# A change to a kernel

A Trainium2 kernel in raw Bass. Each change is traced through the code before it is run; then its result is given, and at the end why.

## The inputs

From the reference program:

~~~python
D_MODEL = 1024
BATCH = 1
SEQ = 256
DEPTH = 2
PL_DIM = 256
N_EVEN = (DEPTH + 1) // 2
N_ODD = DEPTH // 2
CONV_A_WIDTH = D_MODEL
CONV_A_KERNEL = 3
GDN_HEADS = 8
GDN_HEAD_DIM = 128
GDN_WIDTH = GDN_HEADS * GDN_HEAD_DIM
GDN_CONV_KERNEL = 4
GDN_CHUNK = 64
HGRN_HEAD_DIM = 128
HGRN_WIDTH = 2 * D_MODEL
HGRN_HEADS = HGRN_WIDTH // HGRN_HEAD_DIM
HGRN_CHUNK = 32
EVEN_IN = 4 * CONV_A_WIDTH + 4 * GDN_WIDTH + 2 * GDN_HEADS
EVEN_MIX = CONV_A_WIDTH + GDN_WIDTH
ODD_IN = 4 * HGRN_WIDTH
ODD_MIX = HGRN_WIDTH
DEEPNORM_ALPHA = (2.0 * DEPTH) ** 0.25
DEEPNORM_BETA = (8.0 * DEPTH) ** -0.25
NORM_EPS = 1e-5
DEPTH_2 = 1
N_MIXERS = 3
RMS_EPS = 1e-6
BLOCK = 128
NEG = -1e30
SWA_HEAD_DIM = 64
SWA_HEADS = D_MODEL // SWA_HEAD_DIM
SWA_KV_HEADS = SWA_HEADS // 8
SWA_GROUP = SWA_HEADS // SWA_KV_HEADS
WINDOW = 128
SB_HEAD_DIM = 64
SB_HEADS = D_MODEL // SB_HEAD_DIM
RET_QK_DIM = 256
RET_HEADS = D_MODEL // RET_QK_DIM
RET_V_DIM = 2 * RET_QK_DIM
D_FF = 4 * D_MODEL
def setup_inputs(seed=0):
    out = dict(first_inputs(seed))
    for name, value in second_inputs(seed + 1).items():
        if name != "x":
            out[name + "_2"] = value
    return out
def setup_inputs(seed=0):
    import zlib
    import numpy as np
    out = dict(_drawn_inputs(seed))
    spreads = {}
    factors = {'gdn_norm_g': 8.0,
     'lower_bounds': 8.0,
     'hgrn_norm_g': 8.0,
     'attn_norm_2': 6.432,
     'mlp_norm_2': 9.416,
     'final_norm_2': 8.113,
     'swa_sinks_2': 8.0}
    for name, (base, spread) in spreads.items():
        noise = np.random.default_rng([zlib.crc32(name.encode()), seed]).standard_normal(out[name].shape)
        drawn = base * np.exp(spread * noise) if base else spread * noise
        out[name] = __import__('jax').numpy.asarray(drawn.astype(out[name].dtype))
    for name, factor in factors.items():
        out[name] = (out[name] * factor).astype(out[name].dtype)
    return out
~~~

## The kernel

This version passes the check below. Parts that the changes do not touch are left out, as marked.

~~~python
from contextlib import ExitStack
import concourse.bass as bass
from concourse import mybir
F32 = mybir.dt.float32
F32R = mybir.dt.float32r
I32 = mybir.dt.int32
ALU = mybir.AluOpType
ACT = mybir.ActivationFunctionType
AX_X = mybir.AxisListType.X
P = 128
T = 256
NT = T // P
D = 1024
KT = D // P
# ... lines 15 to 29 left out
LEVELS = [1, 2, 4, 8, 16, 32, 64]
# ... lines 31 to 35 left out
TABLE = TAIL + KT * 16
C_ID, C_UPTO, C_AFTER, C_ONES = 0, P, 2 * P, 3 * P
C_NEG = 4 * P
C_NEG1T = C_NEG + 6 * 64
# ... lines 40 to 42 left out
C_ALL = C_DIST + 3 * P + 1
# ... lines 44 to 62 left out
        first = [(name, c, 0, half) for c in range(2) for half in range(2)]
# ... lines 64 to 77 left out
for _n, (_name, _i, _g, _half) in enumerate(LOADS):
# ... lines 79 to 102 left out
    BEFORE[_g] = _used[PAIR[_g]]
    _used[PAIR[_g]] += 1
    _last = PAIR[_g]
# ... lines 106 to 113 stand in the diff
def pe_step(half, s, g):
    return half * len(PE_STEPS) + PE_STEPS.index((s, g)) + 1
def dve_step(half, s, g):
    return half * len(DVE_STEPS) + DVE_STEPS.index((s, g)) + 1
# ... lines 118 to 121 left out
def build(nc, a, units, x_turned, p_turned, table, consts, out):
    with ExitStack() as ctx:
        def sem(name):
            return ctx.enter_context(nc.semaphore(name))
        def sb(name, shape, dt=F32, stack=ctx):
            return stack.enter_context(nc.sbuf_tensor(name, shape, dt))
# ... lines 128 to 130 left out
        con = sb("con", [P, C_ALL])
        columns = sb("columns", [P, TABLE])
        colA = columns[:, 0:STACK_A]
        colB = columns[:, STACK_A:STACK_A + STACK_B]
        gate_rows = columns[:, GATE_ROWS:GATE_ROWS + 2 * GH].rearrange("p (r h) -> p r h", r=2)
        sink_row = columns[:, SINKS:SINKS + AH]
        tail_w = columns[:, TAIL:TABLE].rearrange("p (k c) -> p k c", k=KT)
# ... lines 138 to 143 left out
        ctx.enter_context(nc.sbuf_tensor("quarter_ahead", [P, (192 - used) % 256 // 4], F32))
        x_hi = sb("x_hi", [P, KT, T], F32R)
        x_lo = sb("x_lo", [P, KT, T], F32R)
        rsum = sb("rsum", [P, 2, 4])
        ctx.enter_context(nc.sbuf_tensor("in_step", [P, 8], F32))
# ... lines 149 to 157 left out
        yb_hi = sb("yb_hi", [P, GH, T], F32R)
        yb_lo = sb("yb_lo", [P, GH, T], F32R)
        ident = con[:, C_ID:C_ID + P]
# ... lines 161 to 168 stand in the diff
        nslope = con[:, C_DIST + 3 * P:C_DIST + 3 * P + 1]
        with ExitStack() as ph:
            vT = sb("vT", [P, GH, T], stack=ph)
# ... lines 172 to 180 left out
            EL = sb("EL", [P, 2, 4 * P], stack=ph)
            AT = sb("AT", [P, 2, 4 * P], stack=ph)
            LT = sb("LT", [P, 2, 4 * P], stack=ph)
            XN = sb("XN", [P, 2, 4 * P], stack=ph)
            XT = sb("XT", [P, 2, 4 * P], stack=ph)
# ... lines 186 to 188 left out
            o_gated = (KX[:, 0, :], XT[:, 1, :])
# ... lines 190 to 225 left out
        low_banks = ctx.enter_context(nc.psum_tensor("bank01", [P, 1024], F32))
        SB = [low_banks[:, 0:512], low_banks[:, 512:1024]]
# ... lines 228 to 241 left out
        consts_loaded = sem("consts_loaded")
# ... lines 243 to 271 left out
        h_copied = sem("h_copied")
        ya_u = sem("ya_u")
        ya_tap = sem("ya_tap")
# ... lines 275 to 280 stand in the diff
        gdn_exp = sem("gdn_exp")
        gdn_squares = sem("gdn_squares")
        gdn_level = sem("gdn_level")
# ... lines 284 to 352 left out
        vec_chain, act_chain = sem("vec_chain"), sem("act_chain")
# ... lines 354 to 363 left out
        block = ctx.enter_context(nc.Block())
        @block.sync
        def _(sp):
# ... lines 367 to 371 left out
            for u in range(1, SPLITS):
# ... lines 373 to 380 left out
                if u == 2:
                    sp.dma_start(columns[:, :], table).then_inc(columns_loaded, 16)
                if u == 3:
                    sp.dma_start(con[:, 0:C_NEG], consts[:, 0:C_NEG]).then_inc(rest_loaded, 16)
# ... lines 385 to 424 left out
        def _(pe):
# ... lines 426 to 563 left out
            def gd_dense(n):
# ... lines 565 to 571 left out
                wide_unit(half, pair_of(group, p)[1 if part in ("gd_q", "gd_z") else 0], x_hi, x_lo).then_inc(split_used, 1)
# ... lines 573 to 586 left out
            def unit(g_buf, u):
                return g_buf[:, u * P:(u + 1) * P]
            def block(g_buf, u, b, first=0):
                return g_buf[64 * b:64 * b + 64, first + u * 64:first + (u + 1) * 64]
            def even_odd(ap, s, which):
                return ap.rearrange("p (m t r) -> p m t r", t=2, r=s)[:, :, which, :]
            def crossed(g, s, h, b):
                pair, side = h // 2, h % 2
# ... lines 595 to 601 stand in the diff
                    pe.wait_ge(gdn_vector, dve_step(half, s - 1, g))
# ... lines 603 to 609 stand in the diff
                        continue
                    A, B = SB[2 * g], SB[2 * g + 1]
                    tok = slice(g * P, (g + 1) * P)
# ... lines 613 to 619 left out
                    elif s == 1:
                        pe.wait_ge(conv_silu, 3 * (2 * half + 1) + 2)
                        pe.wait_ge(gdn_vector, dve_step(half, 0, g))
                    elif s == 3:
                        pe.wait_ge(conv_silu, 3 * (2 * half + 2))
                        pe.wait_ge(gdn_vector, dve_step(half, 2, g))
                    elif s < 17:
                        pe.wait_ge(gdn_vector, dve_step(half, s - 1, g))
                    elif s == 17:
                        pe.wait_ge(gdn_vector, dve_step(half, 16, 0))
                    elif s == 18:
                        pe.wait_ge(gdn_vector, dve_step(half, 17, 0))
                    elif s == 19:
# ... lines 633 to 635 left out
                    for u, h in enumerate(heads):
                        o = slice(u * P, (u + 1) * P)
                        if s == 0:
                            pe.matmul(A[:, o], upto, unit(GAF[:, g, :], u), start=True, stop=True)
                            last = pe.matmul(B[:, o], unit(GAF[:, g, :], u), upto, start=True, stop=True)
                        elif s == 1:
                            pe.matmul(A[:, o], kT[:, h, tok], kT[:, h, tok], start=True, stop=True)
                            last = pe.matmul(B[:, o], kT[:, h, tok], qT[:, h, tok], start=True, stop=True)
                        elif s == 2:
                            last = pe.transpose(A[:, o], unit(EL[:, g, :], u), ident)
                            if g == 1:
                                last = pe.matmul(B[:, o], gt[:, 5, 1, h:h + 1].broadcast_to([P, P]), upto, start=True, stop=True)
                        elif s == 3:
                            pe.transpose(A[:, o], kT[:, h, tok], ident)
                            last = pe.transpose(B[:, o], vT[:, h, tok], ident)
# ... lines 651 to 664 stand in the diff
                        elif s == 16 and g == 0:
                            last = pe.matmul(A[:, o], unit(XT[:, 0, :], u), unit(VB[:, 0, :], u), start=True, stop=True)
                        elif s == 16:
                            last = pe.matmul(A[:, o], unit(KX[:, 1, :], u), unit(XT[:, 1, :], u), start=True, stop=True)
                        elif s == 17:
                            last = pe.matmul(B[:, o], unit(KX[:, 0, :], u), unit(XN[:, 0, :], u), start=True, stop=True)
                        elif s == 18:
                            pe.matmul(A[:, o], unit(XT[:, 1, :], u), unit(VB[:, 1, :], u), start=True, stop=False)
                            last = pe.matmul(A[:, o], unit(LT[:, 1, :], u), unit(LT[:, 0, :], u), start=False, stop=True)
                    if s == 14:
                        last.then_inc(gdn_level, 1)
                        for u in range(4):
                            for b in range(2):
                                last = pe.matmul(block(B, u, b), block(XN[:, g, :], u, b), ident64[64 * b:64 * b + 64, :], start=True, stop=True)
                    if s == 19:
                        for j in range(2):
                            u = 2 * g + j
                            pe.matmul(A[:, j * T:j * T + P], unit(XN[:, 0, :], u), unit(AT[:, 0, :], u), start=True, stop=True)
                            pe.matmul(A[:, j * T + P:(j + 1) * T], unit(LT[:, 0, :], u), unit(QD, u), start=True, stop=False)
                            last = pe.matmul(A[:, j * T + P:(j + 1) * T], unit(XN[:, 1, :], u), unit(AT[:, 1, :], u), start=False, stop=True)
                    if s == 20:
                        last = pe.matmul(B[:, :], ones, EL[:, g, :], start=True, stop=True)
                    last.then_inc(gdn_products, 1)
# ... lines 688 to 830 left out
            def q_unit(quarter, half):
# ... lines 832 to 839 left out
                wide_unit(half, bank, x_hi, x_lo).then_inc(split_used, 1)
# ... lines 841 to 893 left out
            first = at["unit"]
            at["unit"] += 4
            for t, c, q in ((0, 0, 2), (1, 0, 2), (0, 0, 3), (1, 0, 3), (0, 1, 2), (0, 1, 3), (1, 1, 2), (1, 1, 3)):
# ... lines 897 to 900 left out
                elif q == 3:
# ... lines 902 to 908 left out
            for c in range(8):
                for q in range(4):
                    if c == 0:
                        pe.wait_ge(mlp_ready, 2 * (q // 2) + 2)
                    dense_feature("up", c, q, x_hi, x_lo)
                    if c == 0 and q == 0:
                        mlp_transposes(1, 1)
# ... lines 916 to 921 stand in the diff
                ah, al = act_tiles(ch)
                wh, wl = unit_ready(u)
                for kk in range(SPLK):
# ... lines 925 to 936 left out
            first = at["unit"]
# ... lines 938 to 958 left out
        def _(act):
            raised = {}
            at = {"unit": 0}
            def link(ins, sem_=act_chain):
                ins.then_inc(sem_, 1)
                settle(sem_)
            def settle(sem_):
                raised[id(sem_)] = raised.get(id(sem_), 0) + 1
                act.wait_ge(sem_, raised[id(sem_)])
# ... lines 968 to 971 left out
            def split_until(end):
                while at["unit"] < min(end, SPLITS):
# ... lines 974 to 979 left out
                    act.activation(whi[:, u % NSPL, first:], unit_slot(u)[:, first:], ACT.Copy).then_inc(hi_done, 1)
# ... lines 981 to 986 left out
            def x_high(b):
                act.activation(x_hi[:, 2 * b:2 * b + 2, :], x_first[:, 2 * b:2 * b + 2, :], ACT.Copy).then_inc(xhi_done, 1)
                settle(xhi_done)
            def take_p(layer):
                act.wait_ge(p_loaded, 16 * (layer + 1))
                act.activation(p_hi[:, :, :], ptk[:, :, :], ACT.Copy).then_inc(p_hi_done, 1)
                settle(p_hi_done)
            def load_rows(layer):
                act.dma_start(ptk[:, :, :], p_turned[layer]).then_inc(p_loaded, 16)
                act.dma_start(gb[:, 0, :], a["ln_g"][layer:layer + 1, :].broadcast_to([P, D])).then_inc(norm_rows, 16)
                act.dma_start(gb[:, 1, :], a["ln_b"][layer:layer + 1, :].broadcast_to([P, D])).then_inc(norm_rows, 16)
# ... lines 998 to 1007 left out
            act.activation(whi[:, 0, 0:SPLK * COLS // 2], unit_slot(0)[:, 0:SPLK * COLS // 2], ACT.Copy).then_inc(first_hi, 1)
# ... lines 1009 to 1015 left out
            def gates():
                act.wait_ge(tail_turned, 1)
                act.activation(gt[:, 0:2, :, :].rearrange("p s t h -> p t s h"),
                    SB[1][:, T:T + 32].rearrange("p (t s h) -> p t s h", t=2, s=2), ACT.Copy).then_inc(tail_copied, 1)
# ... lines 1020 to 1064 left out
            def gdn(half, s):
                for g in range(2):
                    A, B = SB[2 * g], SB[2 * g + 1]
                    if s == 0:
                        act.wait_ge(gdn_products, pe_step(half, 0, g))
                        link(act.activation(A[:, :], A[:, :], ACT.Exp))
                        act.activation(B[:, :], B[:, :], ACT.Exp).then_inc(gdn_exp, 1)
                        settle(gdn_exp)
                    if s == 2 and g == 1:
                        act.wait_ge(gdn_products, pe_step(half, 2, 1))
                        act.activation(B[:, :], B[:, :], ACT.Exp).then_inc(gdn_exp, 1)
                        settle(gdn_exp)
                    if s == 18:
                        act.wait_ge(gdn_vector, dve_step(half, 17, 0))
                        hh = 4 * half + 2 * g
                        link(act.activation(B[:, :].rearrange("p (h t) -> p h t", h=2), qT[:, hh:hh + 2, :], ACT.Square,
                                            scale=(EPS * P * Q_SPREAD) ** 0.5))
                    if s == 19:
                        act.wait_ge(gdn_products, pe_step(half, 19, g))
                        act.activation(EL[:, g, :], A[:, :], ACT.Square).then_inc(gdn_squares, 1)
                        settle(gdn_squares)
                    if s == 20:
                        act.wait_ge(gdn_products, pe_step(half, 20, g))
                        link(act.activation(B[:, :], B[:, :], ACT.Ln, scale=1.0 / P, bias=EPS * Q_SPREAD * 1e-6))
                        act.activation(B[:, :], B[:, :], ACT.Exp, scale=-0.5).then_inc(gdn_rstd, 1)
                        settle(gdn_rstd)
                if s == 20:
                    for g in range(2):
                        act.wait_ge(gdn_vector, dve_step(half, 20, g))
                        hh = 4 * half + 2 * g
                        act.activation(yb_hi[:, hh:hh + 2, :], VB[:, g, :].rearrange("p (h t) -> p h t", h=2), ACT.Copy).then_inc(gdn_hi, 1)
                        settle(gdn_hi)
            def ya(j):
                group_ready("hcbz", j)
                bank = pair_of("hcbz", j)
                if j > 0:
                    act.wait_ge(ya_u, j)
                act.activation(hs[:, :], bank[0][:, 0:T], ACT.Copy).then_inc(h_copied, 1)
# ... lines 1103 to 1108 stand in the diff
                    act.wait_ge(ya_done, j)
                w = CONV_A + 2 * 8 + j
                act.activation(yf[:, :], pair_of("hcbz", j)[0][:, T:2 * T], ACT.Identity, scale=colB[:, w:w + 1]).then_inc(ya_tap, 1)
                settle(ya_tap)
            def ya_high(j):
                act.wait_ge(ya_done, j + 1)
                act.activation(ya_hi[:, j, :], pair_of("hcbz", j)[1][:, 0:T], ACT.Copy).then_inc(ya_hi_done, 1)
                settle(ya_hi_done)
            for n in range(GD_STEPS):
# ... lines 1118 to 1131 left out
                if n == 8:
                    act.dma_start(con[:, C_NEG:C_PICK], consts[:, C_NEG:C_PICK]).then_inc(consts_loaded, 16)
                if n == 40:
                    act.dma_start(con[:, C_PICK:], consts[:, C_PICK:]).then_inc(consts_loaded, 16)
                if n == 7:
                    act.activation(tail_hi[:, :, :], tail_w[:, :, :], ACT.Copy).then_inc(tail_split, 1)
                    settle(tail_split)
                if n == 9:
                    act.wait_ge(tail_out, 1)
                    act.activation(hs[0:16, :], SB[1][0:16, 0:T], ACT.Copy).then_inc(tail_rows, 1)
# ... lines 1142 to 1147 stand in the diff
                        ya(j)
                    if r == 5:
                        ya_first(j)
# ... lines 1151 to 1155 left out
                if n + 1 in GDN_FIRST:
                    tables(LOG_TABLES)
                    if n + 1 == GDN_FIRST[0]:
                        act.wait_ge(gate_sums, 1)
# ... lines 1160 to 1165 stand in the diff
                        settle(lb_exp)
                if n in GDN_AT:
# ... lines 1168 to 1174 stand in the diff
                act.wait_ge(ln_mean, 2 * layer + t + 1)
                link(act.activation(mv[:, t, 2:3], mv[:, t, 1:2], ACT.Ln, bias=EPS))
                act.activation(mv[:, t, 2:3], mv[:, t, 2:3], ACT.Exp, scale=-0.5).then_inc(ln_rstd, 1)
                settle(ln_rstd)
            def ln_high(layer, t):
                for c in range(2):
                    act.wait_ge(ln_turned, part_count(layer, t, c))
                    act.activation(ya_hi[:, 4 * c:4 * c + 4, t * P:(t + 1) * P], pair_of(OUT[layer], c)[t][:, :].rearrange("p (k t) -> p k t", k=4),
                        ACT.Copy).then_inc(ln_hi, 1)
# ... lines 1184 to 1194 left out
            def x2_high(layer, c, t):
# ... lines 1196 to 1200 left out
                act.activation(x_hi[:, 4 * c:4 * c + 4, tok], bank[:, :].rearrange("p (k t) -> p k t", k=4), ACT.Copy).then_inc(x2_hi, 1)
# ... lines 1202 to 1247 left out
            def hg_move(p, n):
# ... lines 1249 to 1252 left out
                act.activation(ranked(p, n + 1)[:, :, :, 0:s], hw[:, n % 2, :].rearrange("p (m b c) -> p m b c", b=2, c=8 * s)[:, :, :, 0:s],
                               ACT.Copy).then_inc(hg_moved, 1)
                settle(hg_moved)
            def hg_value(p):
# ... lines 1257 to 1259 left out
                act.activation(vtok[:, p % 2, :], pair_of("vz", p)[0][:, :], ACT.Copy).then_inc(hg_v, 1)
# ... lines 1261 to 1268 left out
            def hg_squares(p):
# ... lines 1270 to 1276 left out
                act.activation(sq_hi[:, :], sqo[:, :], ACT.Copy).then_inc(hg_sq_high, 1)
# ... lines 1278 to 1285 left out
            def hg_high(p):
                act.wait_ge(hg_y, p + 1)
                hi = (ya_hi, yb_hi)[p // 4]
                act.activation(hi[:, 2 * (p % 4):2 * (p % 4) + 2, :], SB[3][:, :].rearrange("p (h t) -> p h t", h=2), ACT.Copy).then_inc(hg_hi, 1)
# ... lines 1290 to 1319 left out
            act.dma_start(gb[:, 0, :], a["final_norm_2"].rearrange("(o n) -> o n", o=1).broadcast_to([P, D])).then_inc(norm_rows, 16)
            split_until(ATT_FIRST + 6 + AHEAD)
            def sinks(t):
                rows = lg[:, t % 3, :].rearrange("p (h c) -> p h c", h=2)[:, :, P:2 * P + 2:P + 1]
                act.activation(rows, sink_row[:, 2 * t:2 * t + 2].unsqueeze(2).broadcast_to([P, 2, 2]), ACT.Copy, scale=-1.0).then_inc(att_sink, 1)
# ... lines 1325 to 1327 left out
            for t in range(11):
# ... lines 1329 to 1340 left out
                if t >= 3:
                    act.wait_ge(att_o, t - 2)
                    act.activation(ya_hi[:, t - 3, :], SB[(t - 3) % 2][:, 0:T], ACT.Copy).then_inc(att_hi, 1)
# ... lines 1344 to 1346 left out
            def mlp_high(c, t):
                act.wait_ge(mlp_gained, 2 * c + t + 1)
                bank, tok = pair_of("o_att", c)[t], slice(t * P, (t + 1) * P)
                act.activation(x_hi[:, 4 * c:4 * c + 4, tok], bank[:, :].rearrange("p (k t) -> p k t", k=4), ACT.Copy).then_inc(mlp_hi, 1)
# ... lines 1351 to 1360 left out
            for c in range(8):
                split_until(FIRST_SPLIT[("up", c, 0)] + 4 + AHEAD)
                bank = pair_of("up", c)
                for b in range(2):
                    act.wait_ge(relu_done, 2 * c + b + 1)
                    link(act.activation(bank[b][:, :], bank[b][:, :], ACT.Square))
                    act.activation(act_tiles(c)[0][:, 2 * b:2 * b + 2, :], bank[b][:, :].rearrange("p (k t) -> p k t", k=2), ACT.Copy).then_inc(a_hi_done, 1)
# ... lines 1368 to 1379 left out
        def _(vec):
            raised = {}
            def link(ins, sem_=vec_chain):
                ins.then_inc(sem_, 1)
                settle(sem_)
            def settle(sem_):
                raised[id(sem_)] = raised.get(id(sem_), 0) + 1
                vec.wait_ge(sem_, raised[id(sem_)])
# ... lines 1388 to 1394 left out
            def x_low(b):
                vec.wait_ge(xhi_done, b + 1)
                two = slice(2 * b, 2 * b + 2)
                vec.tensor_tensor(x_lo[:, two, :], x_first[:, two, :], x_hi[:, two, :].bitcast(F32), ALU.subtract).then_inc(x_ready, 1)
# ... lines 1399 to 1416 left out
            def gates():
# ... lines 1418 to 1426 left out
                vec.scalar_tensor_tensor(gt[:, 5, :, :], gt[:, 5, :, :], -1.0,
                    gate_rows[:, 0, :].unsqueeze(1).broadcast_to([P, NT, GH]), ALU.mult, ALU.mult).then_inc(gates_ready, 1)
# ... lines 1429 to 1431 left out
            def four(ap):
                return ap.rearrange("p (u c) -> p u c", u=4)
# ... lines 1434 to 1468 left out
            def gate_factors(half):
                hh = slice(4 * half, 4 * half + 4)
                vec.wait_ge(k_norms, half + 1)
                link(vec.tensor_tensor(gt[:, 3, :, hh], gt[:, 2, :, hh], kn[:, 2, :, hh], ALU.mult))
                link(vec.tensor_tensor(gt[:, 8, :, hh], gt[:, 2, :, hh], kn[:, 3, :, hh], ALU.mult))
                link(vec.tensor_tensor(gt[:, 7, 1, hh], gt[:, 6, 1, hh], gt[:, 8, 1, hh], ALU.mult))
            def all64(m, rows=slice(0, P)):
                return m[rows].unsqueeze(1).broadcast_to([rows.stop - rows.start, 4, 64])
            def blocks(ap, first=0):
                return ap[:, first:first + 256].rearrange("p (u c) -> p u c", u=4)
            def banks(g):
                return (low_banks, high_banks)[g][:, :].rearrange("p (d c) -> p d c", d=2)
            def columns(ap, s, which):
                return ap.rearrange("p (n t r) -> p n t r", t=2, r=s)[:, :, which, :]
            def gdn(half, s):
                for g in range(2):
                    if (s, g) not in DVE_STEPS:
                        continue
                    if s == 14:
                        vec.wait_ge(gdn_level, 2 * half + g + 1)
                    else:
                        vec.wait_ge(gdn_products, pe_step(half, s, g))
                    A, B = SB[2 * g], SB[2 * g + 1]
                    if s == 0:
                        vec.wait_ge(gdn_exp, 3 * half + g + 1)
                        link(vec.tensor_tensor(four(EL[:, g, :]), four(A[:, :]), heads(g, 8, half), ALU.mult))
# ... lines 1495 to 1501 stand in the diff
                        if g == 1:
                            vec.wait_ge(gdn_exp, 3 * half + 3)
                            link(vec.tensor_tensor(four(QD), qT[:, 4 * half:4 * half + 4, P:T], four(B[:, :]), ALU.mult))
                        upper, lower = slice(0, 64), slice(64, P)
                        link(vec.tensor_copy(LT[upper, g, :].rearrange("p (h u c) -> p h u c", h=2, u=4),
# ... lines 1507 to 1517 stand in the diff
                        vec.tensor_tensor(four(VB[:, g, :]), four(B[:, :]), heads(g, 3, half), ALU.mult).then_inc(gdn_vector, 1)
                        settle(gdn_vector)
                    elif s == 15:
                        vec.tensor_copy(four(XT[0:64, g, :])[:, :, 64:P], blocks(B[0:64, :])).then_inc(gdn_vector, 1)
# ... lines 1522 to 1558 stand in the diff
                    elif s == 16:
                        vec.tensor_scalar(LT[:, 1, :], A[:, :], -1.0, None, ALU.mult).then_inc(gdn_vector, 1)
                        settle(gdn_vector)
                    elif s == 17:
                        vec.tensor_copy(LT[:, 0, :], B[:, :]).then_inc(gdn_vector, 1)
                        settle(gdn_vector)
                    elif s == 18:
                        vec.tensor_copy(XN[:, 1, :], A[:, :]).then_inc(gdn_vector, 1)
                        settle(gdn_vector)
                    elif s == 19:
                        vec.wait_ge(gdn_squares, 2 * half + g + 1)
                        link(vec.tensor_tensor(EL[:, g, :], B[:, :], EL[:, g, :], ALU.add), gdn_both)
                        vec.wait_ge(z_gain, 2 * half + g + 1)
                        hh = 4 * half + 2 * g
                        vec.scalar_tensor_tensor(o_gated[g].rearrange("p (h t) -> p h t", h=2), A[:, :].rearrange("p (h t) -> p h t", h=2),
                            colB[:, GDNG:GDNG + 1], szb[:, hh:hh + 2, :], ALU.mult, ALU.mult).then_inc(gdn_vector, 1)
                        settle(gdn_vector)
                    elif s == 20:
                        vec.wait_ge(gdn_rstd, 2 * half + g + 1)
                        vec.tensor_tensor(VB[:, g, :], B[:, :], o_gated[g], ALU.mult).then_inc(gdn_vector, 1)
# ... lines 1579 to 1606 left out
            for n in range(GD_STEPS):
                if n == GDN_FIRST[0]:
                    vec.wait_ge(consts_loaded, 16)
# ... lines 1610 to 1616 left out
                if n == GDN_FIRST[0] + 8:
                    gate_products(1)
                if n == GDN_FIRST[0] + 16:
                    bound_parts()
                if n == GDN_FIRST[1] + 8:
                    bounds()
                for p in range(GH // 2):
                    r = n - 8 * p
                    if r == 6:
                        take_k_sums(p)
                    if 2 <= r < 8:
# ... lines 1628 to 1633 stand in the diff
                        ya(j)
                    if r == 5:
# ... lines 1636 to 1646 stand in the diff
                vec.tensor_tensor(p_lo[:, :, :], ptk[:, :, :], p_hi[:, :, :].bitcast(F32), ALU.subtract).then_inc(p_ready, 1)
                settle(p_ready)
            def part_stats(c, i):
                link(vec.bn_stats(stats[:, i, c, :], xtok[:, i, c * COLS:(c + 1) * COLS]))
            def row_stats(squares):
                for i in range(NT):
                    link(vec.bn_aggr(mv[:, i, 0:2], stats[:, i, :, :].rearrange("p c s -> p (c s)")), mean_done if i and not squares else vec_chain)
                if squares:
                    link(vec.tensor_tensor(mv[:, :, 3:4], mv[:, :, 0:1], mv[:, :, 0:1], ALU.mult))
                    vec.tensor_tensor(mv[:, :, 1:2], mv[:, :, 1:2], mv[:, :, 3:4], ALU.add).then_inc(mean_done, 1)
                    settle(mean_done)
            def out_residual(layer, t):
                if layer == 0 and t == 0:
                    vec.wait_ge(tokens_loaded, 16)
                for c in range(2):
# ... lines 1662 to 1666 left out
                    link(vec.scalar_tensor_tensor(bank[:, :], xtok[:, t, cols], ALPHA, bank[:, :], ALU.mult, ALU.add))
# ... lines 1668 to 1758 left out
            def hg_diagonal(p):
# ... lines 1760 to 1762 left out
                for b in range(2):
                    rows = slice(64 * b, 64 * b + 64)
                    mask = ident[rows, rows].unsqueeze(1).broadcast_to([64, 4, 64]).bitcast(I32)
                    link(vec.copy_predicated(four(AA[rows, p % 2, :])[:, :, rows], mask, SB[1][rows, 0:256].rearrange("p (u c) -> p u c", u=4)),
                         hg_picked if b else vec_chain)
            def hg_blocks(p, n):
# ... lines 1769 to 1789 left out
                for b in range(2):
# ... lines 1791 to 1793 left out
                    mask = pick[s][rows, cols].rearrange("p (m c) -> p m c", c=6 * s).unsqueeze(1).broadcast_to([64, 4, 16 // s, 6 * s])
# ... lines 1795 to 1819 left out
            vec.wait_ge(consts_loaded, 32)
# ... lines 1821 to 1869 left out
            vec.scalar_tensor_tensor(ka[:, :, :], bank[0][:, :].rearrange("p (k t) -> p k t", k=2), nslope,
                root[:, :].unsqueeze(1).broadcast_to([P, 2, T]), ALU.mult, ALU.mult).then_inc(att_in, 1)
# ... lines 1872 to 1928 left out
            def o_residual(c, t):
# ... lines 1930 to 1934 left out
                vec.tensor_tensor(o, o, pair_of("o_att", c)[t][:, :], ALU.add).then_inc(r_done, 1)
# ... lines 1936 to 1966 left out
            for c in range(8):
                group_ready("up", c)
                bank = pair_of("up", c)
                for b in range(2):
                    tiles = bank[b][:, :].rearrange("p (k t) -> p k t", k=2)
                    vec.scalar_tensor_tensor(tiles, tiles, 0.0, root[:, :].unsqueeze(1).broadcast_to([P, 2, T]), ALU.max, ALU.mult).then_inc(relu_done, 1)
# ... lines 1973 to 1981 left out
            def end_square(i, parts):
                link(vec.bn_aggr(mv[:, i, 0:2], parts.rearrange("p c s -> p (c s)")))
                vec.scalar_tensor_tensor(mv[:, i, 1:2], mv[:, i, 0:1], mv[:, i, 0:1], mv[:, i, 1:2], ALU.mult, ALU.add).then_inc(mean_done, 1)
# ... lines 1985 to 1999 left out
            link(vec.tensor_tensor(o, o, pair_of("down", 0)[1][:, :], ALU.add), end_sum)
# ... lines 2001 to 2004 left out
            link(vec.tensor_tensor(o, o, pair_of("down", 1)[1][:, :], ALU.add))
            for b in range(2):
                vec.wait_ge(down_part, 5 + b)
                cols = slice(COLS + b * T, COLS + (b + 1) * T)
                link(vec.tensor_tensor(xtok[:, 1, cols], xtok[:, 1, cols], SB[b][:, 0:T], ALU.add), end_sum)
# ... lines 2010 to 2015 left out
def shape_constants():
    import numpy as np
    i, j = np.arange(P)[:, None], np.arange(P)[None, :]
    out = np.zeros((P, C_ALL), np.float32)
    out[:, C_ID:C_ID + P] = i == j
    out[:, C_UPTO:C_UPTO + P] = i <= j
    out[:, C_AFTER:C_AFTER + P] = i > j
# ... lines 2023 to 2030 stand in the diff
        block = np.arange(P) // s % 4
        rows = np.stack([block == b for b in (0, 0, 0, 1, 2, 1)], 1)
        mask = (same[:, :, None] & rows[:, None, :])[:, :, :, None].repeat(s, 3)
        out[:, C_PICK + 192 * n:C_PICK + 192 * (n + 1)] = mask.reshape(P, 192)
    key = np.arange(2 * P)[None, :]
    dist = P + i - key
    out[:, C_DIST:C_DIST + 2 * P] = np.where((dist >= 0) & (dist < P), dist, 1e30)
    out[:, C_DIST + 2 * P:C_DIST + 3 * P] = out[:, C_DIST + P:C_DIST + 2 * P]
    out[:, C_DIST + 3 * P] = np.where(np.arange(P) < 64, -2.0 ** (8.0 / AH), -2.0 ** (16.0 / AH))
    return out
def unit_layout(a, entry, part):
    import numpy as np
    name, i, g, half = entry
# ... lines 2044 to 2054 left out
    if name == "hcbz":
        w = a["w_in_even"][0][k0:k0 + SPLK * P]
        return tiles(np.concatenate([w[:, s * D + i * P:s * D + (i + 1) * P] for s in range(4)], 1))
# ... lines 2058 to 2109 left out
~~~

## The check

Each version is built for the chip and then run in the instruction-level simulator with its race detector on. The run must end, and the outputs must be finite and agree with the reference within bounds. A version can fail by a data race, a semaphore race, a deadlock, NaN or inf, wrong values, a read of memory that it has not written, or a refusal by the build. The simulator fills memory that was never written with NaN and refuses most reads of bytes that still belong to an earlier tile.

## Change 1, to the kernel above

~~~diff
--- before.py
+++ after.py
@@ -106,8 +106,8 @@
 TURNED = {g: i + 1 for i, g in enumerate(g for g in GROUPS if g not in UNITS_DONE)}
 GSTEPS = 21
 GDN_FIRST = (17, 44)
-GDN_BEHIND = [0, 1, 2, 4, 6] + list(range(7, 19)) + [19, 20, 22, 24]
-GDN_AT = {GDN_FIRST[half] + n: (half, s) for half in range(2) for s, n in enumerate(GDN_BEHIND)}
+GDN_BEHIND = [first + list(range(7, 20)) + [20, 22, last] for first, last in (([0, 1, 2, 4, 6], 25), ([0, 1, 2, 4, 6], 24))]
+GDN_AT = {GDN_FIRST[half] + n: (half, s) for half in range(2) for s, n in enumerate(GDN_BEHIND[half])}
 Q_SPREAD = 128.0
 PE_STEPS = [(s, g) for s in range(GSTEPS) for g in range(2) if (s, g) not in ((17, 1), (18, 0))]
 DVE_STEPS = PE_STEPS
@@ -161,8 +161,8 @@
         upto = con[:, C_UPTO:C_UPTO + P]
         after = con[:, C_AFTER:C_AFTER + P]
         ones = con[:, C_ONES:C_ONES + P]
-        neg = {s: con[:, C_NEG + i * 64:C_NEG + (i + 1) * 64] for i, s in enumerate(LEVELS[:6])}
-        neg1t = con[:, C_NEG1T:C_NEG1T + 64]
+        low = {s: con[:, C_NEG + i * 64:C_NEG + (i + 1) * 64] for i, s in enumerate(LEVELS[:6])}
+        low1 = low[1].bitcast(I32)
         ident64 = con[:, C_BLOCK:C_BLOCK + 64]
         pick = {s: con[:, C_PICK + 192 * i:C_PICK + 192 * (i + 1)].bitcast(I32) for i, s in enumerate((1, 4, 16))}
         dist = con[:, C_DIST:C_DIST + 3 * P]
@@ -275,6 +275,7 @@
         ya_done = sem("ya_done")
         ya_hi_done = sem("ya_hi_done")
         ya_ready = sem("ya_ready")
+        unit_blocks = sem("unit_blocks")
         gdn_gates = sem("gdn_gates")
         gdn_products = sem("gdn_products")
         gdn_vector = sem("gdn_vector")
@@ -595,7 +596,7 @@
                 across = int(side != b)
                 if s % 2 == 0:
                     return pe.matmul(block(SB[2 * g + across], pair, side), block(LT[:, g, :], h, b), block(XN[:, g, :], h, b), start=True, stop=True)
-                return pe.matmul(SB[2 * g + side][64 * b:64 * b + 64, pair * 32:(pair + 1) * 32], block(EL[:, g, :], 2 * pair + b, side, 256),
+                return pe.matmul(SB[2 * g + side][64 * b:64 * b + 64, pair * 32:(pair + 1) * 32], block(XN[:, g, :], 2 * pair + b, side, 256),
                                  even_odd(block(EL[:, g, :], 2 * across + pair, side), LEVELS[(s - 5) // 2 + 1], 0), start=True, stop=True)
             def turned_inverse(half, s):
                 for g in range(2):
@@ -603,7 +604,7 @@
                     for pair in range(2):
                         pe.transpose(unit(SB[2 * g], 2 + pair), unit(XN[:, g, :], pair), ident)
             def gdn(half, s):
-                if s in (6, 8, 10, 12):
+                if s in (4, 6, 8, 10, 12):
                     turned_inverse(half, s)
                 for g in range(2):
                     if (s, g) not in PE_STEPS:
@@ -651,14 +652,7 @@
                         elif s == 14:
                             last = pe.matmul(block(A, u, 1), block(LT[:, g, :], u, 0, 256), block(XN[:, g, :], u, 0), start=True, stop=True)
                         elif s == 15:
-                            last = pe.matmul(block(B, u, 0), block(EL[:, g, :], u, 1), block(EL[:, g, :], u, 1, 256), start=True, stop=True)
-                        elif s == 4:
-                            for b in range(2):
-                                last = pe.matmul(block(A, u, b), block(LT[:, g, :], u, b), block(XN[:, g, :], u, b), start=True, stop=True)
-                        elif s == 5:
-                            for b in range(2):
-                                last = pe.matmul(B[64 * b:64 * b + 64, u * 32:(u + 1) * 32], block(EL[:, g, :], u, b, 256),
-                                                 even_odd(block(EL[:, g, :], u, b), LEVELS[1], 0), start=True, stop=True)
+                            last = pe.matmul(block(B, u, 0), block(EL[:, g, :], u, 1), unit(XT[:, g, :], u)[64:P, 64:P], start=True, stop=True)
                         elif s < 14:
                             for h, b in ((2 * (u % 2), u // 2), (2 * (u % 2) + 1, 1 - u // 2)):
                                 last = crossed(g, s, h, b)
@@ -916,6 +910,7 @@
                 if c == 0:
                     pe.wait_ge(rstd_done, 2)
                     root_row()
+                    pe.matmul(SB[2][:, :], x_hi[:, 0, 0:P], x_hi[:, 0:2, :], start=True, stop=True)
             def down_unit(u, c, chunk, tiles, last=False):
                 ch = chunk // 2
                 pe.wait_ge(a_ready, chunk + 1)
@@ -1103,6 +1098,13 @@
                 settle(h_copied)
                 act.activation(bank[1][:, T:2 * T], bank[1][:, T:2 * T], ACT.Silu).then_inc(h_copied, 1)
                 settle(h_copied)
+            def blank(half):
+                act.wait_ge(consts_loaded, 16)
+                if half:
+                    act.wait_ge(gdn_products, pe_step(0, 19, 1))
+                act.activation(XN[:, :, 0:256].rearrange("p g (u c) -> p g u c", c=64),
+                               ident64.unsqueeze(1).unsqueeze(1).broadcast_to([P, 2, 4, 64]), ACT.Copy).then_inc(unit_blocks, 1)
+                settle(unit_blocks)
             def ya_first(j):
                 act.wait_ge(ya_u, j + 1)
                 if j > 0:
@@ -1142,6 +1144,8 @@
                     settle(tail_rows)
                 if n == 12:
                     gates()
+                if n == GDN_FIRST[1]:
+                    gdn(1, 0)
                 for j in range(KT):
                     r = n - FIRST_YA - 4 * j
                     if r == 4:
@@ -1160,6 +1164,7 @@
                         act.activation(gt[:, 6, :, :], SB[3][:, 0:2 * GH].rearrange("p (t h) -> p t h", t=2), ACT.Exp).then_inc(gate_exp, 1)
                         settle(gate_exp)
                     key_norms(GDN_FIRST.index(n + 1))
+                    blank(GDN_FIRST.index(n + 1))
                     if n + 1 == GDN_FIRST[1]:
                         act.wait_ge(lb_diff, 1)
                         act.activation(lbc[:, 0:2, :], lbc[:, 0:2, :], ACT.Exp).then_inc(lb_exp, 1)
@@ -1168,7 +1173,8 @@
                     half, s = GDN_AT[n]
                     if s in (0, 20):
                         tables(LOG_TABLES)
-                    gdn(half, s)
+                    if n != GDN_FIRST[1]:
+                        gdn(half, s)
                     if s in (2, 20):
                         tables(SILU_TABLES)
             def tile_rstd(layer, t):
@@ -1495,7 +1501,7 @@
                         vec.tensor_tensor(four(AT[:, g, :]), four(B[:, :]), all4(upto), ALU.mult).then_inc(gdn_vector, 1)
                         settle(gdn_vector)
                     elif s == 1:
-                        link(vec.tensor_tensor(EL[:, g, :], A[:, :], EL[:, g, :], ALU.mult))
+                        link(vec.scalar_tensor_tensor(EL[:, g, :], A[:, :], -1.0, EL[:, g, :], ALU.mult, ALU.mult))
                         vec.tensor_tensor(AT[:, g, :], B[:, :], AT[:, g, :], ALU.mult).then_inc(gdn_vector, 1)
                         settle(gdn_vector)
                     elif s == 2:
@@ -1507,11 +1513,9 @@
                                              A[upper, :].rearrange("p (u h c) -> p h u c", u=4, h=2)))
                         vec.tensor_copy(blocks(LT[lower, g, :]), four(A[lower, :])[:, :, 64:P]).then_inc(gdn_vector, 1)
                         settle(gdn_vector)
-                        link(vec.tensor_tensor(blocks(XN[upper, g, :]), four(EL[upper, g, :])[:, :, 0:64], all64(neg[1], upper), ALU.mult))
-                        link(vec.tensor_tensor(blocks(XN[lower, g, :]), four(EL[lower, g, :])[:, :, 64:P], all64(neg[1], lower), ALU.mult))
-                        link(vec.tensor_tensor(blocks(XN[:, g, :]), blocks(XN[:, g, :]), all64(ident64), ALU.add))
-                        link(vec.tensor_tensor(blocks(EL[:, g, :], 256), blocks(LT[:, g, :]), all64(neg1t), ALU.mult))
-                        link(vec.tensor_tensor(blocks(EL[:, g, :], 256), blocks(EL[:, g, :], 256), all64(ident64), ALU.add))
+                        vec.wait_ge(unit_blocks, half + 1)
+                        link(vec.copy_predicated(blocks(XN[upper, g, :]), all64(low1, upper), four(EL[upper, g, :])[:, :, 0:64]))
+                        link(vec.copy_predicated(blocks(XN[lower, g, :]), all64(low1, lower), four(EL[lower, g, :])[:, :, 64:P]))
                         link(vec.memset(four(XT[lower, g, :])[:, :, 0:64], 0.0))
                     elif s == 3:
                         link(vec.tensor_tensor(four(KX[:, g, :]), four(A[:, :]), heads(g, 6 + g, half), ALU.mult))
@@ -1522,37 +1526,28 @@
                         settle(gdn_vector)
                     elif s < 16:
                         lv = LEVELS[(s - 4) // 2 + 1]
-                        if s == 4:
-                            vec.tensor_tensor(blocks(EL[:, g, :]), blocks(A), all64(neg[lv]), ALU.mult).then_inc(gdn_vector, 1)
-                            settle(gdn_vector)
-                        elif s % 2 == 0:
+                        if s % 2 == 0:
                             if s == 14:
-                                link(vec.tensor_scalar(EL[64:P, g, 0:256], A[64:P, 0:256], -1.0, None, ALU.mult))
+                                link(vec.tensor_copy(EL[64:P, g, 0:256], A[64:P, 0:256]))
                             else:
                                 both = banks(g)[:, :, 0:128].rearrange("p d (i c) -> p d i c", i=2)
-                                mask = all64(neg[lv]).rearrange("p (d i) c -> p d i c", d=2)
+                                mask = all64(low[lv]).rearrange("p (d i) c -> p d i c", d=2)
                                 link(vec.tensor_tensor(EL[:, g, 0:256].rearrange("p (d i c) -> p d i c", d=2, i=2), both, mask, ALU.mult))
                             if s == 14:
                                 vec.wait_ge(gdn_products, pe_step(half, s, g))
-                            if s == 14:
-                                vec.tensor_copy(EL[:, g, 256:512], B[:, 0:256]).then_inc(gdn_vector, 1)
-                            elif s == 6:
-                                vec.tensor_copy(EL[:, g, 256:512], A[:, 256:512]).then_inc(gdn_vector, 1)
+                                link(vec.tensor_copy(four(XT[0:64, g, :])[:, :, 0:64], blocks(B[0:64, :])))
+                                link(vec.tensor_copy(four(XT[64:P, g, :])[:, :, 64:P], blocks(B[64:P, :])), gdn_vector)
+                                continue
+                            if s == 4:
+                                vec.tensor_copy(XN[:, g, 256:512], A[:, 256:512]).then_inc(gdn_vector, 1)
                             else:
-                                vec.tensor_copy(columns(EL[:, g, 256:512], lv // 2, 1), columns(A[:, 256:512], lv // 2, 1)).then_inc(gdn_vector, 1)
+                                vec.tensor_copy(columns(XN[:, g, 256:512], lv // 2, 1), columns(A[:, 256:512], lv // 2, 1)).then_inc(gdn_vector, 1)
                             settle(gdn_vector)
-                            if s == 14:
-                                link(vec.tensor_copy(four(XT[0:64, g, :])[:, :, 0:64], blocks(EL[0:64, g, :], 256)))
-                                link(vec.tensor_copy(four(XT[64:P, g, :])[:, :, 64:P], blocks(EL[64:P, g, :], 256)))
-                        elif s > 5:
+                        else:
                             for side in range(2):
                                 o = XN[:, g, 0:256].rearrange("p (i e m t r) -> p i e m t r", i=2, e=2, t=2, r=lv)[:, :, side, :, 0, :]
                                 got = banks(g)[:, side, 0:64].rearrange("p (i m r) -> p i m r", i=2, r=lv)
                                 link(vec.tensor_tensor(o, got, o, ALU.add), gdn_vector if side else vec_chain)
-                        else:
-                            o = columns(XN[:, g, 0:256], lv, 0)
-                            vec.tensor_tensor(o, B[:, 0:128].rearrange("p (n r) -> p n r", r=lv), o, ALU.add).then_inc(gdn_vector, 1)
-                            settle(gdn_vector)
                     elif s == 16 and g == 0:
                         vec.tensor_copy(XN[:, 0, :], A[:, :]).then_inc(gdn_vector, 1)
                         settle(gdn_vector)
@@ -1628,6 +1623,9 @@
                         conv(p, "kqv"[(r - 2) // 2], r % 2)
                 if n == 12:
                     gates()
+                if n == GDN_FIRST[1]:
+                    gate_factors(1)
+                    gdn(1, 0)
                 for j in range(KT):
                     r = n - FIRST_YA - 4 * j
                     if r == 4:
@@ -1636,11 +1634,11 @@
                         ya_conv(j)
                     if r == 6:
                         ya_low(j)
-                if n in GDN_FIRST:
-                    gate_factors(GDN_FIRST.index(n))
+                if n == GDN_FIRST[0]:
+                    gate_factors(0)
                 if n - 1 in GDN_AT and GDN_AT[n - 1][1] == 20:
                     gdn_low(GDN_AT[n - 1][0])
-                if n in GDN_AT:
+                if n in GDN_AT and n != GDN_FIRST[1]:
                     gdn(*GDN_AT[n])
             def take_p(layer):
                 vec.wait_ge(p_hi_done, layer + 1)
@@ -2023,8 +2021,8 @@
     out[:, C_ONES:C_ONES + P] = 1
     r, c = i % 64, j[:, 0:64]
     for n, s in enumerate(LEVELS[:6]):
-        out[:, C_NEG + n * 64:C_NEG + (n + 1) * 64] = np.where((r // s % 2 == 1) & (c // s == r // s - 1), -1, 0)
-    out[:, C_NEG1T:C_NEG1T + 64] = np.where((c % 2 == 1) & (r == c - 1), -1, 0)
+        out[:, C_NEG + n * 64:C_NEG + (n + 1) * 64] = np.where((r // s % 2 == 1) & (c // s == r // s - 1), 1, 0)
+    out[:, C_NEG1T:C_NEG1T + 64] = np.where((c % 2 == 1) & (r == c - 1), 1, 0)
     out[:, C_BLOCK:C_BLOCK + 64] = r == c
     for n, s in enumerate((1, 4, 16)):
         same = np.arange(P)[:, None] // (4 * s) == np.arange(P // (4 * s))[None, :]
~~~

### Trace

1. The hunks in order.
- `GDN_BEHIND` becomes one list per half; only half 0's s=20 moves.
- `neg` becomes `low`, with +1 masks, plus an int32 view `low1`; `neg1t` goes.
- New semaphore `unit_blocks`.
- `crossed`, odd s: lhsT comes from XN[256:512] instead of EL[256:512].
- `turned_inverse` also runs at s=4; PE's own s=4 and s=5 branches go; s=15's rhs is an XT block.
- PE gains a matmul into SB[2] after `root_row()`.
- ACT gains `blank(half)`, writing XN[:, :, 0:256].
- ACT and DVE issue `gdn(1, 0)` earlier within n=44, on DVE with `gate_factors(1)`.
- DVE negates EL at s=1, builds XN by `copy_predicated` at s=2, and changes s=5 and the even steps from 4 to 14.
- The constants lose their sign.

2. Schedule. The list is 5 + 13 + 3 = 21 entries, as GSTEPS. The old list was 5 + 12 + 4 = 21 with s=17 at 19 and s=18 at 20, the same as now. Half 0 has s=19 at 17+22=39 and s=20 at 42 (was 41). `gdn_low(0)` follows at n=43, before half 1's n=44. Half 1 still ends at 68. No two keys of `GDN_AT` collide.

3. Sign. Was a minus kept twice or lost? s=1 stores -(A*EL). s=2 transposes EL into A and DVE copies that to LT, so LT is negative too. Even steps form LT.T @ XN and mask with +1: the former value. At s=14 the scale by -1 becomes a plain copy, again with LT negative. At s=2, XN = identity with entries (r odd, c=r-1) replaced by -L, the former I + (-1)*L. EL's later contents (masked products, then the squares at s=19) do not depend on the old sign. The signs agree throughout.

4. Level 2 in the crossed form. At s=4, `lv = LEVELS[1] = 2`. For u=0 the pairs are (h,b)=(0,0),(1,1). h=1,b=1: side=1, across=0, output SB[2g][64:128, 0:64] from rows 64:128 of LT and XN. DVE reads `banks(g)[:, :, 0:128]` as d=across, i=pair and writes EL block 2*across+pair. At s=5, PE reads `block(EL, 2*across+pair, side)` with `LEVELS[0+1]`=2, the columns of the even blocks of width 2, 32 of them, and lhsT `block(XN, 2*pair+b, side, 256)`. The transpose of unit `pair` puts head parity on partitions and block b on columns 64b, which is that address. DVE's add has i=2, e=2, m=16, t=2, r=2: 256 columns, and `got` is 2*16*2=64. Every index fits.

5. Is the transposed copy complete? s=4 copies all of A[:, 256:512]. At s=6, lv=4, and only odd blocks of width 2 are copied; the level-2 update changed rows r in odd 2-blocks, which are columns after the transpose. At s=12, lv=32, width 16, the same rule holds. XN[256:512] is therefore written before its first read at s=5, in both halves.

6. Ordering at s=4. Does `turned_inverse(half, 4)` read XN before DVE finished it? XN is written after s=2's `gdn_vector` increment, but PE waits `dve_step(half, 3, g)`, issued on DVE after each XN link was waited on. That same wait covers DVE's reads of A (KX) and B (VB) at s=3, so the bank is free. DVE then waits `pe_step(half, 4, g)`, whose matmul follows the transposes; the Trainium skill's TensorE page says MATMULs start and complete in program order. At s=6, DVE overwrites XN[256:512] after `pe_step(half, 6, g)`, later than s=5's reads.

7. s=14 and s=15. DVE waits `gdn_level`, copies A[64:P] while PE writes B (different banks), waits `pe_step`, then reads B straight into XT; the second copy carries the single `gdn_vector` increment and `link` settles it. `continue` skips no second increment: the old path had one. PE s=15 waits `dve_step(half, 14, g)`, so XT[64:P, 64:P] is written and B free. That block equals the old EL[64:P, 256+64u:]. The removed hop through EL takes no guard with it.

8. `blank`. Half 0 at n=16 waits `consts_loaded` 16; the first DMA went out at n=8. Does it cover `ident64`? Its range is C_NEG:C_PICK, and the old s=2 read `ident64` from DVE after waiting 16 as well. Half 1 at n=43 waits 16 again after the second DMA was issued at n=40. Could mixed increments meet this? The same engine already saw 16 at n=16, before issuing the second, so that wait is met whatever lands. For XN: `pe_step(0, 19, 1)` follows all PE reads of XN in half 0, and PE s=19 itself follows DVE's XN write at s=18. DVE half 1 waits `unit_blocks` 2 before predication. The ACT pattern is [P,2,4,64] on both sides. Aliases of XN before n=16 would be in omitted lines; the declaration shows a separate tensor.

9. Does the early `gdn(1, 0)` close a cycle? On ACT it waits only PE's s=0 products; on DVE also `gdn_exp` and `k_norms`, raised by ACT at n=43. PE's dense work at n=44 would have to need a bank freed by `ya` in n=44. Groups take four steps and are handled at r=4..6, so a pair reused at r=8 was released two steps earlier. PE's exact waits are omitted; the visible spacing gives no cycle. The Exp uses tables loaded at n=43.

10. `copy_predicated` has an int32 mask view and fp32 data, with all operands on the same partitions, like the existing call in `hg_diagonal`. Mask value 1.0 has nonzero bits.

11. The SB[2] matmul: x_hi is read after `mlp_ready`; out is 128 x 512 fp32, one bank, and `even_odd` already pairs a 2-D output with a 3-D rhs. Nothing printed in the MLP reads SB[2]; the tail uses SB[0] and SB[1]. Which bank `root_row` fills is omitted, so a conflict there is possible but not shown.

12. Weighing: the algebra, indices and waits of the new inverse close. The riskiest access is ACT's write to XN in half 1, closed by `act.wait_ge(gdn_products, pe_step(0, 19, 1))`. Remaining doubt sits on the SB[2] write and the hidden PE order at n=44. The forecast is a pass.

Verdict before the run: it passes the check (chance of passing: 77 in 100).

### Result

The version passed the check. It also gave the right result on a Trainium2 chip.

## Why change 1 passed

A near version failed with a data race:

~~~text
PsumBankConflict: PSUM bank conflict (core 0): PE WRITE(bank01) and the earlier DVE READ(bank01) both use PSUM bank 5, partitions 0-31, and nothing orders them: the earlier instruction is DVE instruction #166 and engine PE is only synchronized with DVE instructions through #165.
Prior Instruction I-11515 : DVE TensorCopy wait:S[gdn_vector]>=29 out=[dt.float32@XT_set:[[1024, 64], [128, 4], [1, 64]]] in=[dt.float32@bank01_set+512:[[1024, 64], [1, 256]]]  update:S[vec_chain]++1
[cut]
~~~

From that version to this one:

~~~diff
--- before.py
+++ after.py
@@ -1536,7 +1536,6 @@
                             if s == 14:
                                 vec.wait_ge(gdn_products, pe_step(half, s, g))
-                                vec.tensor_copy(four(XT[64:P, g, :])[:, :, 64:P], blocks(B[64:P, :])).then_inc(gdn_vector, 1)
-                                settle(gdn_vector)
                                 link(vec.tensor_copy(four(XT[0:64, g, :])[:, :, 0:64], blocks(B[0:64, :])))
+                                link(vec.tensor_copy(four(XT[64:P, g, :])[:, :, 64:P], blocks(B[64:P, :])), gdn_vector)
                                 continue
                             if s == 4:
~~~

The easiest place to break is DVE step 14. Bank B now goes straight into XT by two copies, while PE step 15 waits only for `dve_step(half, s - 1, g)` before it writes `block(B, u, 0)`, rows 0 to 63 of B.

The line that keeps this right is `link(vec.tensor_copy(four(XT[64:P, g, :])[:, :, 64:P], blocks(B[64:P, :])), gdn_vector)`. It issues last and carries the only `gdn_vector` increment. The copy of `B[0:64, :]` before it is waited for on `vec_chain`, so the increment covers both reads.

The near version raised `gdn_vector` on the 64:P copy and then read `B[0:64, :]`. The message shows that later read: a TensorCopy that waits for `gdn_vector` >= 29, reads `bank01_set+512` on 64 partitions and updates only `vec_chain`. For half 0, step 14, g = 0, the count is 2*14 + 0 + 1 = 29, so PE was released one instruction early: #165 is covered, #166 is not. The PE write is likely the first matmul of step 15; the message names only the engine.

The rule comes from the message and the PSUM page: two engines on one bank and quadrant need an order, whatever the bytes. An increment orders only what was finished before it.

The trace in hindsight. The forecast was right. Step 7 decided it: one increment, on the second copy, before `dve_step(half, 14, g)` frees B. It does not say that the order of the two copies matters, which is what the near version shows.

One detail of step 9 is wrong as written: it has both `gdn_exp` and `k_norms` raised by ACT at n=43. `gdn_exp` for half 1, step 0 is raised inside ACT's own `gdn(1, 0)`, at n=44; only the key norms come at n=43. The early call sits at the same n on both engines, and that ACT call waits only for PE's step 0 products, so the slip does not change the forecast. The counts in steps 2, 4 and 5 recompute.

Step 9 rests on left-out PE waits and a guess about group spacing. Step 11 rests on the unseen bank of `root_row()` and on unseen `pair_of("up", c)` banks. Step 8's claim that PE step 19 follows DVE's step 18 rests on a left-out wait.

The passing check settles the doubts about a cycle at n = 44 and about a detected conflict on SB[2]. The chip's right result is reported separately.

To carry over. When a staging copy is removed so that several VectorE reads drain a PSUM bank directly, check that the increment releasing TensorE's next write to that bank comes only after the last of those reads. Check this by bank and quadrant, including the rows that the next matmul's operands do not need.
